# A change to a kernel

A Trainium2 kernel in raw Bass. Each change is traced through the code before it is run; then its result is given, and at the end why.

## The inputs

From the reference program:

~~~python
D_MODEL = 1024
BATCH = 1
SEQ = 1024
DEPTH = 1
DEC_BATCH = 8
DEC_SEQ = 1
PAST_LEN = 2048
PAGE_SIZE = 128
MLA_HEADS = 8
QK_NOPE = 64
QK_ROPE = 32
QK_HEAD = QK_NOPE + QK_ROPE
V_HEAD = 64
Q_LORA = 256
KV_LORA = 256
ROPE_THETA = 10000.0
Q_BLOCK = 128
MLA_SCALE = QK_HEAD ** -0.5
C_CONV = 512
CONV_W = 31
MEM_TOKENS = 256
MEM_HEADS = 4
MEM_HD = 128
MEM_W = MEM_HEADS * MEM_HD
MEM_SCALE = MEM_HD ** -0.5
N_BRANCH = 3
IN_COLS = Q_LORA + KV_LORA + QK_ROPE + 2 * C_CONV + MEM_W + N_BRANCH * D_MODEL
N_EXPERTS = 64
TOP_K = 8
D_EXPERT = 256
D_SHARED = 256
ROUTED_SCALE = 2.5
MOE_BLOCK = 128
EPS = 1e-6
kernel_name = 'mla_conformer_memory_moe_decode_step'
~~~

The reference program's inputs, by name, type and shape:

~~~text
x_prompt: float32 [1, 1024, 1024]
x_sample: float32 [8, 1, 1024]
mem_prompt: float32 [1, 256, 1024]
cache_latent: float32 [1, 160, 128, 256]
cache_krope: float32 [1, 160, 128, 32]
state_conv: float32 [1, 8, 30, 512]
cache_mem_k: float32 [1, 8, 256, 4, 128]
cache_mem_v: float32 [1, 8, 256, 4, 128]
page_table: int32 [8, 16]
g_attn_norm: float32 [1, 1024]
w_in: float32 [1, 1024, 5152]
g_q_lora: float32 [1, 256]
w_uq: float32 [1, 256, 768]
g_q_mla: float32 [1, 96]
g_kv_lora: float32 [1, 256]
w_uk: float32 [1, 256, 8, 64]
w_uv: float32 [1, 256, 8, 64]
g_k_mla: float32 [1, 96]
w_o_mla: float32 [1, 512, 1024]
w_dw: float32 [1, 31, 512]
b_dw: float32 [1, 512]
g_conv_ln: float32 [1, 512]
b_conv_ln: float32 [1, 512]
w_conv_out: float32 [1, 512, 1024]
g_mem_norm: float32 [1, 1024]
w_mem_kv: float32 [1, 1024, 1024]
g_q_mem: float32 [1, 128]
g_k_mem: float32 [1, 128]
w_o_mem: float32 [1, 512, 1024]
w_out: float32 [1, 1024, 1024]
g_ffn_norm: float32 [1, 1024]
w_router: float32 [1, 1024, 64]
b_router: float32 [1, 64]
w_e_gate: float32 [1, 64, 1024, 256]
w_e_up: float32 [1, 64, 1024, 256]
w_e_down: float32 [1, 64, 256, 1024]
w_s_gate: float32 [1, 1024, 256]
w_s_up: float32 [1, 1024, 256]
w_s_down: float32 [1, 256, 1024]
~~~

## The kernel

This version passes the check below. Parts that the changes do not touch are left out, as marked.

~~~python
from contextlib import ExitStack
import numpy as np
import concourse.bass as bass
from concourse import mybir
F32 = mybir.dt.float32
BF16 = mybir.dt.bfloat16
I32 = mybir.dt.int32
ALU = mybir.AluOpType
ACT = mybir.ActivationFunctionType
AX = mybir.AxisListType
P = 128
D = 1024
# ... lines 13 to 15 left out
DB = 8
TOK = SEQ + DB
NHEAD, NOPE, ROPE, VH = 8, 64, 32, 64
# ... lines 19 to 22 left out
KC = CC // P
CW = 31
HIST = CW - 1
MT = 256
MH, MHD = 4, 128
MW = MH * MHD
PAST = 2048
PAGE = 128
NPAGE = PAST // PAGE
# ... lines 32 to 39 left out
SC_MEM = MHD ** -0.5
def spread(ap, n, at=1):
    v = ap.unsqueeze(at)
    shape = list(v.shape)
    shape[at] = n
    return v.broadcast_to(shape)
# ... lines 46 to 58 left out
    def sb(self, name, shape, dt=F32):
        return self.stack.enter_context(self.nc.sbuf_tensor(name, shape, dt))
# ... lines 61 to 85 left out
def stage_front(nc, a, o, keep):
    W2 = 2 * MW
    NMEM = 2
    ROWS_TILES = NMEM + NT + 1
    with Core(nc) as c:
# ... lines 91 to 106 left out
        pT = [c.ps(f"front_pT{i}", 1024) for i in range(2)]
        pK = [c.ps(f"mem_pK{t}") for t in range(NMEM)]
        pV = [c.ps(f"mem_pV{t}") for t in range(NMEM)]
        S = {n: c.sem("p_" + n) for n in """gains_in k_w_in v_w_in next_in squares mean rsq h_ready h_psum hT_ready k_psum v_psum k_out v_ready
            k_step k_mean k_rsq k_ready kT_psum kT_ready stored""".split()}
# ... lines 112 to 286 left out
def stage_tokens(nc, a, o, keep):
    SM = 16
    MEM = NHEAD
# ... lines 290 to 292 left out
    with Core(nc) as c:
# ... lines 294 to 332 left out
        pS = [c.ps(f"pS{i}") for i in range(2)]
# ... lines 334 to 337 left out
        S = {n: c.sem("t_" + n) for n in """gains_in stored proj_psum proj_free lat_mean lat_rsq c_ready
            qk_mean qk_rsq qk_ready act_psum act_free vec_psum vec_free s_psum s_free bias_ready p_ready recip scaled pv_psum o_ready
            o_stored vsteps fill_psum fill_free late_in""".split()}
# ... lines 341 to 398 left out
        with c.block() as block:
# ... lines 400 to 434 left out
            def _(act):
                taken = 0
                def fill_take(t, place):
                    nonlocal taken
                    while 2 * (taken + 1) <= halves_by[t, place]:
                        act.wait_ge(S["fill_psum"], taken + 1)
                        if taken >= 2:
                            act.wait_ge(fill_stored[taken % 2], 16 * (taken // 2))
                        act.activation(staged[taken % 2][:, :], pG[:, 0:GN], ACT.Copy).then_inc(S["fill_free"], 1)
                        taken += 1
                def lat_take(t):
# ... lines 446 to 458 left out
                    act.activation(junk_kv[0:r, :], second[0:r, 0:LORA], ACT.Square, accum_out=ss[0:r, 2:3]).then_inc(S["proj_free"], 1)
# ... lines 460 to 464 left out
                def take_c(t):
                    r = rows_of(t)
                    for u in range(2):
                        fill_take(t - 1, f"c{u}")
                        act.wait_ge(S["act_psum"], act_after["c", t] - 1 + u)
                        act.activation(cT[:, 4 * u:4 * u + 4, 0:r], pA[:, 0:4 * r].rearrange("p (k n) -> p k n", k=4), ACT.Copy).then_inc(S["act_free"], 1)
# ... lines 471 to 474 left out
                def vk_take(t):
                    r = rows_of(t)
                    if t < NT:
                        act.wait_ge(S["proj_psum"], products["v", t])
                        act.activation(V[:, t, :], bank_of["v", t][:, :], ACT.Copy).then_inc(S["proj_free"], 1)
# ... lines 480 to 494 left out
                def exps(t, i):
# ... lines 496 to 498 left out
                    if i == MEM:
                        for m in range(MH):
                            e = act.activation(b[:, m * MT:(m + 1) * MT], b[:, m * MT:(m + 1) * MT], ACT.Exp, bias=nb[:, MEM + m:MEM + m + 1],
                                               scale=SC_MEM, accum_out=ls[:, MEM + m:MEM + m + 1])
# ... lines 503 to 506 left out
                def take_p(t, i):
                    n = order[t, i]
                    for lo, hi, on_act in parts_of(t, i):
                        if on_act:
# ... lines 511 to 513 left out
                            act.activation(PT[n % 2][:, lo:hi, :], pA[:, 0:(hi - lo) * P].rearrange("p (k n) -> p k n", n=P), ACT.Copy).then_inc(S["act_free"], 1)
                def take_o(t, w):
# ... lines 516 to 520 left out
                    act.activation(ob[:, :], pO[:, :], ACT.Copy).then_inc(S["o_ready"], 1)
                    act.wait_ge(S["o_ready"], done)
                    act.dma_start(keep.o_dram[tile, :, w, :], ob[:, :]).then_inc(S["o_stored"], 16)
                def take_q(t):
                    for u in range(2):
                        fill_take(t - 1, ("qk", "qk1")[u])
                        act.wait_ge(S["act_psum"], act_after["q", t] - 1 + u)
                        act.activation(qT[t % 2][:, 4 * u:4 * u + 4, :], pA[0:QH, :].rearrange("p (h n) -> p h n", h=4), ACT.Copy).then_inc(S["act_free"], 1)
# ... lines 529 to 559 left out
            def _(v):
# ... lines 561 to 564 left out
                def lat_norm(t):
# ... lines 566 to 572 left out
                    v.tensor_scalar(n1[0:r, 3:7], ss[0:r, 4:8], 1.0 / MHD, EPS, ALU.mult, ALU.add).then_inc(S["lat_mean"], 1)
# ... lines 574 to 580 left out
                def lat_scale(t):
# ... lines 582 to 587 left out
                    v.tensor_tensor(heads(qmn[0:r, :], MH), heads(qmn[0:r, :], MH), spread(g_qm[0:r, :], MH), ALU.mult).then_inc(S["c_ready"], 1)
# ... lines 589 to 618 left out
                def maximum(t, i):
# ... lines 620 to 624 left out
                    if i == MEM:
                        for m in range(MH):
                            v.wait_ge(S["s_psum"], first + m // 2 + 1)
# ... lines 628 to 633 left out
                        v.tensor_scalar(nb[:, MEM:MEM + MH], mx[:, MEM:MEM + MH], -SC_MEM, None, ALU.mult).then_inc(S["bias_ready"], 1)
                        return
                    parts = parts_of(t, i)
                    for u, (lo, hi, _) in enumerate(parts):
                        w = (hi - lo) * P
                        v.wait_ge(S["s_psum"], first + u + 1)
# ... lines 640 to 647 left out
                def scale(t, i):
# ... lines 649 to 652 left out
                    v.reciprocal(rl[:, at], ls[:, at]).then_inc(S["recip"], 1)
                    v.wait_ge(S["recip"], n + 1)
                    if i == MEM:
                        v.tensor_tensor(heads(b[:, :], MH), heads(b[:, :], MH), spread(rl[:, at], MT, 2), ALU.mult).then_inc(S["scaled"], 1)
# ... lines 657 to 698 left out
            def _(pe):
                filled = 0
                def fill(t, place):
                    nonlocal filled
                    while filled < halves_by[t, place]:
                        u, half = divmod(filled, 2)
                        b, g = divmod(u, 3)
                        if half == 0:
                            pe.wait_ge(fill_w_in[b % 2], 16 * (b // 2) + 16)
                            if u:
                                pe.wait_ge(S["fill_free"], u)
                        for k in range(4 * half, 4 * half + 4):
                            mm = pe.matmul(pG[:, 0:GN], ring[b % 2][:, k, :], keep.hT[:, k, g * GN:(g + 1) * GN], start=k == 0, stop=k == KD - 1)
                        if half == 1:
                            mm.then_inc(S["fill_psum"], 1)
# ... lines 714 to 762 left out
                def scores(t, i):
                    first = scores_before[t, i]
                    if i == MEM:
                        for u in range(2):
# ... lines 767 to 770 left out
                            mm.then_inc(S["s_psum"], 1)
# ... lines 772 to 775 left out
                    for u, (lo, hi, _) in enumerate(parts_of(t, i)):
                        if first + u >= 2:
                            pe.wait_ge(S["s_free"], first + u - 1)
                        pe.matmul(pS[(first + u) % 2][:, 0:(hi - lo) * P], qT[t % 2][:, i, :], kT[:, i, lo * P:hi * P], start=True, stop=True).then_inc(S["s_psum"], 1)
# ... lines 780 to 838 left out
def stage_sample(nc, a, o, keep):
    LC = LORA + 1
    NG = NPAGE // 4
    JH = NPAGE * NHEAD
    MJ = MT // P
    W = 3
    Q = 32
    GN = TOK // 3
    NFILL = 3 * len(LATE_COLUMNS)
    EARLY = 4
    with Core(nc) as c:
# ... lines 850 to 852 left out
        w_uv = c.sb("ws_uv", [P, KL, NHEAD * VH])
        g_k = c.sb("gs_k", [P, QH])
        table = c.sb("pages", [1, DB * NPAGE], I32)
        spare = keep.mergedT[:, :, :].rearrange("p k n -> p (k n)")
        lat = [spare[:, p * NPAGE * LC:(p + 1) * NPAGE * LC].rearrange("p (n l) -> p n l", l=LC) for p in range(2)]
        lat.append(c.sb("lat2", [P, NPAGE, LC])[:, :, :])
        krp = [c.sb(f"krp{p}", [P, NPAGE, ROPE]) for p in range(2)]
        mk = [c.sb(f"mk{p}", [P, MJ, MW]) for p in range(2)]
        mvs = [c.sb(f"mvs{p}", [P, MJ, MW]) for p in range(2)]
        cT = [c.sb(f"cTs{p}", [P, KL, NPAGE * P]) for p in range(2)]
# ... lines 863 to 866 left out
        q_a = c.sb("q_a", [P, KL, DB, Q])
        q_bd = c.sb("q_bd", [P, DB, 4 * NHEAD])
        q_mT = c.sb("q_mT", [P, MH, DB])
        sn = c.sb("sn", [DB, NHEAD])
        snr = c.sb("snr", [1, DB, NHEAD])
# ... lines 872 to 877 stand in the diff
        krT = [c.sb(f"krT{p}", [P, NG, P]) for p in range(2)]
        sq = [c.sb(f"sqs{p}", [P, NHEAD, NOPE]) for p in range(2)]
        ssk = [c.sb(f"ssk{p}", [P, 4, NG, NHEAD]) for p in range(2)]
        sskr = c.sb("sskr", [P, NPAGE])
        half = c.sb("half", [P, 4 * NHEAD])
        rk = [c.sb(f"rk{p}", [P, 4, NG, NHEAD]) for p in range(2)]
        sT = c.sb("sT", [P, 4, P])
        pick = c.sb("pick", [P, NG, NHEAD])
# ... lines 886 to 905 stand in the diff
        pQ, pS, pX, pR = c.ps("pQs"), c.ps("pSs"), c.ps("pXs"), c.ps("pRs")
# ... lines 907 to 913 stand in the diff
            return pK[u % 2 if u < EARLY or u == NFILL - 1 else (u + 1) % 2]
        lat_in = [[c.sem(f"s_lat_in{p}_{g}") for g in range(NG)] for p in range(W)]
        kr_in = [c.sem(f"s_kr_in{p}") for p in range(2)]
# ... lines 917 to 919 left out
        with c.block() as block:
            @block.sync
            def _(sp):
# ... lines 923 to 930 left out
                def page_of(b, n):
                    return sp.value_load(table[0:1, b * NPAGE + n:b * NPAGE + n + 1], min_val=0, max_val=NPHYS - 1)
# ... lines 933 to 936 left out
                def memory(b):
                    sp.dma_start(mk[b % 2][:, :, :], a["cache_mem_k"][0][b].rearrange("(j p) h d -> p j (h d)", p=P)).then_inc(mk_in[b % 2], 16)
                    if b >= 2:
                        sp.wait_ge(S["ctx_psum"], b - 1)
                    sp.dma_start(newb[0:1, b % 2, 0:LORA], keep.ckv[b:b + 1, :]).then_inc(new_in[b % 2], 16)
                    sp.dma_start(mvs[b % 2][:, :, :], a["cache_mem_v"][0][b].rearrange("(j p) h d -> p j (h d)", p=P)).then_inc(mv_in[b % 2], 16)
                for n in range(NPAGE):
                    latent(0, n, page_of(0, n))
                    if n == 3:
                        sp.dma_start(pick[:, :, :], a["k_pick"].rearrange("p (g h) -> p g h", g=NG)).then_inc(S["pick_in"], 16)
# ... lines 947 to 952 left out
                sp.wait_ge(S["fill_psum"], 3)
                late_weights(2)
                for b in range(1, DB):
                    if b >= W:
                        sp.wait_ge(S["ctx_psum"], b - W + 1)
# ... lines 958 to 961 left out
                    for n in range(NPAGE):
# ... lines 963 to 966 left out
                sp.wait_ge(S["fill_psum"], 6)
                late_weights(3)
                sp.wait_ge(S["fill_psum"], 9)
                sp.dma_start(keep.first_w[:, :, :], a["w_in"][0].rearrange("(k p) n -> p k n", p=P)[:, :, C_GATE:C_GATE + P]).then_inc(S["next_in"], 16)
                sp.wait_ge(S["next_in"], 16)
            @block.gpsimd
            def _(pool):
# ... lines 974 to 977 left out
                pool.memset(onesr[:, :], 1.0).then_inc(S["cleared"], 1)
# ... lines 979 to 981 left out
                pool.wait_ge(S["set_v"], 4)
                pool.dma_start(snr[0:1, :, :], sn[:, :]).then_inc(S["set_p"], 16)
                pool.wait_ge(S["cleared"], 9)
                for b in range(DB):
# ... lines 986 to 992 stand in the diff
            def _(act):
                def fill_take(u):
                    b, g = divmod(u, 3)
                    act.wait_ge(S["fill_psum"], u + 1)
                    if u >= 2:
                        act.wait_ge(fill_stored[u % 2], 16 * (u // 2))
                    act.activation(staged[u % 2][:, :], fill_bank(u)[:, 0:GN], ACT.Copy).then_inc(S["fill_free"], 1)
                    act.wait_ge(S["fill_free"], u + 1)
                    act.dma_start(keep.late_dram[b, :, g * GN:(g + 1) * GN], staged[u % 2][:, :]).then_inc(fill_stored[u % 2], 16)
                fill_take(0)
                fill_take(1)
                act.wait_ge(S["set_d"], 1)
                act.activation(w_ukT[:, :, 0:4, :].rearrange("p k h n -> p h k n"), pT[0:NOPE, :].rearrange("p (h k n) -> p h k n", h=4, k=KL), ACT.Copy).then_inc(S["set_a"], 1)
                act.wait_ge(S["set_d"], 2)
                act.activation(w_ukT[:, :, 4:8, :].rearrange("p k h n -> p h k n"), pT[0:NOPE, :].rearrange("p (h k n) -> p h k n", h=4, k=KL), ACT.Copy).then_inc(S["set_a"], 1)
                act.wait_ge(S["set_d"], 3)
                act.activation(q_gT[:, :, :], pR[0:NOPE, 0:NHEAD * DB].rearrange("p (h b) -> p h b", h=NHEAD), ACT.Copy).then_inc(S["set_a"], 1)
                act.activation(q_bd[:, :, :].rearrange("p b e -> p e b"), pS[:, 0:4 * NHEAD * DB].rearrange("p (e b) -> p e b", b=DB), ACT.Copy)
                act.activation(q_mT[:, :, :], pQ[:, 0:MH * DB].rearrange("p (h b) -> p h b", h=MH), ACT.Copy).then_inc(S["set_a"], 1)
                act.wait_ge(S["set_d"], 4)
                act.wait_ge(S["cleared"], 9)
                act.activation(q_a[:, :, :, 0:NHEAD].rearrange("p k b h -> p k h b"), pX[:, 0:KL * NHEAD * DB].rearrange("p (k h b) -> p k h b", k=KL, h=NHEAD),
                               ACT.Copy).then_inc(S["set_a"], 1)
                def take(b, g):
# ... lines 1017 to 1019 left out
                    act.activation(cT[b % 2][:, :, 4 * g * P:4 * (g + 1) * P].rearrange("p k (n q) -> p n k q", n=4), pT[:, :].rearrange("p (n k q) -> p n k q", n=4, k=KL),
                                   ACT.Copy).then_inc(S["cT_ready"], 1)
                def rope_squares(b):
                    act.wait_ge(kr_in[b % 2], 16 * NPAGE * (b // 2 + 1))
# ... lines 1024 to 1035 stand in the diff
                take(0, 0)
                for b in range(DB):
                    for n in range(NPAGE):
                        g = n // 4
                        act.wait_ge(S["kn_psum"], NPAGE * b + n + 1)
                        act.wait_ge(S["ss_ready"], max(0, NPAGE * b + n - 1))
                        act.activation(sq[n % 2][:, :, :], heads(pK[n % 2][:, :], NHEAD), ACT.Square).then_inc(S["sq_ready"], 1)
                        if n % 4 == 1 and g + 1 < NG:
                            take(b, g + 1)
                        if n == 13 and b + 1 < DB:
# ... lines 1046 to 1060 stand in the diff
                    fill_take(u)
                for r in range(2):
                    act.wait_ge(fill_stored[r], 16 * (NFILL // 2))
# ... lines 1064 to 1070 stand in the diff
                v.tensor_tensor(prod, q3, k3, ALU.mult).then_inc(S["set_v"], 1)
                v.wait_ge(S["set_v"], 2)
                for i in range(4):
                    e = v.tensor_copy(q_x[:, i, :, i * ROPE:(i + 1) * ROPE], q3[:, :, NOPE:QH])
                e.then_inc(S["set_v"], 1)
                v.tensor_reduce(sn[:, :], prod, AX.X, ALU.add).then_inc(S["set_v"], 1)
                def rope(b):
                    own = Steps(S["rot_v"], b, 3)
                    cos, sin = keep.cos[:, 0:NPAGE, :], keep.sin[:, 0:NPAGE, :]
                    v.wait_ge(kr_in[b % 2], 16 * NPAGE * (b // 2 + 1))
                    own.mark(v.tensor_tensor(kg, krp[b % 2][:, :, :], spread(g_k[:, NOPE:QH], NPAGE), ALU.mult))
# ... lines 1082 to 1087 left out
                    v.tensor_tensor(krot[:, :, 0:16], kc[:, :, 0:16], ks[:, :, 16:32], ALU.subtract)
# ... lines 1089 to 1092 left out
                    v.tensor_reduce(sskr[:, :], kr2[:, :, :], AX.X, ALU.add).then_inc(S["rot_v"], 1)
                    own.n += 1
                    own.wait(v)
                    v.tensor_scalar(sskr[:, :], sskr[:, :], 1.0 / QH, EPS, ALU.mult, ALU.add).then_inc(S["passed"], 1)
                    own.end()
                def norms(b, g):
                    v.wait_ge(S["ss_ready"], NPAGE * b + 4 * g + 4)
                    v.wait_ge(S["passed"], b + 1)
# ... lines 1101 to 1146 stand in the diff
                        if b >= 2 and n == 0:
                            v.wait_ge(S["r_ready"], NG * (b - 1))
                        v.wait_ge(S["sq_ready"], NPAGE * b + n + 1)
                        v.tensor_reduce(ssk[b % 2][:, n % 4, n // 4, :], sq[n % 2][:, :, :], AX.X, ALU.add).then_inc(S["ss_ready"], 1)
                        if b >= 1 and n == 2:
                            scale(b - 1)
                        if n == (3 if b else 10):
                            rope(b)
                        if b >= 1:
                            if n == 4:
# ... lines 1157 to 1164 stand in the diff
                                finish(b - 1)
                        if n % 4 == 3 and (b >= 1 or n == 15):
                            norms(b, n // 4)
                        if b == 0 and 11 <= n < 14:
# ... lines 1169 to 1178 stand in the diff
            def _(pe):
                I = keep.ident
                I8 = I[0:DB, 0:DB]
                def fill(u):
# ... lines 1183 to 1185 left out
                    if u >= 2:
                        pe.wait_ge(S["fill_free"], u - (u != NFILL - 1))
                    if u == EARLY:
                        pe.wait_ge(S["sq_ready"], NPAGE * DB)
                    for k in range(KD):
                        mm = pe.matmul(fill_bank(u)[:, 0:GN], fill_w[b % 2][:, k, :], keep.hT[:, k, g * GN:(g + 1) * GN], start=k == 0, stop=k == KD - 1)
                    mm.then_inc(S["fill_psum"], 1)
# ... lines 1193 to 1195 left out
                for half_ in range(2):
                    pe.wait_ge(S["set_a"], half_)
                    for h in range(4):
                        for k in range(KL):
                            at = (h * KL + k) * P
                            hh = 4 * half_ + h
                            mm = pe.transpose(pT[0:NOPE, at:at + P], w_uk[:, k, hh * NOPE:(hh + 1) * NOPE], I[:, :])
                    mm.then_inc(S["set_d"], 1)
                pe.wait_ge(S["set_v"], 4)
                for h in range(NHEAD):
                    pe.transpose(pR[0:NOPE, h * DB:(h + 1) * DB], q_g[:, h, :], I8)
                for i in range(4):
                    for h in range(NHEAD):
                        at = (i * NHEAD + h) * DB
                        pe.transpose(pS[:, at:at + DB], q_x[:, i, h, :], I8)
                for h in range(MH):
                    mm = pe.transpose(pQ[:, h * DB:(h + 1) * DB], keep.qmn[0:DB, h * P:(h + 1) * P], I8)
                mm.then_inc(S["set_d"], 1)
                pe.wait_ge(S["set_a"], 3)
                for k in range(KL):
                    for h in range(NHEAD):
                        at = (k * NHEAD + h) * DB
                        mm = pe.matmul(pX[:, at:at + DB], w_ukT[:, k, h, :], q_gT[:, h, :], start=True, stop=True)
                mm.then_inc(S["set_d"], 1)
                def turn(b, g):
                    pe.wait_ge(lat_in[b % W][g], 64 * (b // W + 1))
                    pe.wait_ge(S["cT_ready"], NG * b + g)
                    if g == 1 and b >= 1:
                        pe.wait_ge(S["mkT_ready"], b)
                    for i in range(4):
                        for k in range(KL):
                            mm = pe.transpose(pT[:, (i * KL + k) * P:(i * KL + k + 1) * P], lat[b % W][:, 4 * g + i, k * P:(k + 1) * P], I[:, :])
                    mm.then_inc(S["cT_psum"], 1)
                def page(b, n):
                    pe.wait_ge(S["cT_ready"], NG * b + n // 4 + 1)
                    pe.wait_ge(S["sq_ready"], max(0, NPAGE * b + n - 1))
                    for k in range(KL):
                        mm = pe.matmul(pK[n % 2][:, :], cT[b % 2][:, k, n * P:(n + 1) * P], w_uk[:, k, :], start=k == 0, stop=k == KL - 1)
                    mm.then_inc(S["kn_psum"], 1)
                def turn_memory(b):
# ... lines 1236 to 1253 stand in the diff
                    mm.then_inc(S["q_psum"], 1)
                def to_keys(b):
# ... lines 1256 to 1262 stand in the diff
                        pe.wait_ge(S["pick_in"], 32)
                    by_group = pS[:, 0:JH].rearrange("p (i g h) -> p i g h", i=4, g=NG)
                    for g in range(NG):
                        pe.matmul(by_group[:, :, g, :], krT[b % 2][:, g, :], q_bd[:, b, :], start=True, stop=True)
                    for i in range(4):
# ... lines 1268 to 1289 stand in the diff
                    for i in range(4):
                        for g in range(NG):
# ... lines 1292 to 1306 stand in the diff
                fill(2)
                fill(3)
                turn(0, 0)
                for b in range(DB):
                    for n in range(NPAGE):
                        if b == 0 and n < 2:
                            pe.wait_ge(S["fill_free"], EARLY - 1 + n)
# ... lines 1314 to 1318 left out
                        if b >= 1:
                            if n == 1:
                                to_keys(b - 1)
                            if n == 4:
                                by_key(b - 1)
                            if n == 6:
# ... lines 1325 to 1330 stand in the diff
                                turn_context(b - 1)
                    turn_memory(b)
                    if b == 0:
# ... lines 1334 to 1339 left out
                fill(5)
                by_key(DB - 1)
                fill(6)
# ... lines 1343 to 1348 stand in the diff
                turn_context(DB - 1)
                fill(10)
                pe.wait_ge(S["ctxT_ready"], DB)
                pe.wait_ge(S["uv_in"], 16)
                pe.wait_ge(S["fill_free"], 10)
                for h in range(NHEAD):
                    for k in range(KL):
                        mm = pe.matmul(pK[0][0:DB, h * VH:(h + 1) * VH], ctxT[:, k, h, :], w_uv[:, k, h * VH:(h + 1) * VH], start=k == 0, stop=k == KL - 1)
                mm.then_inc(S["end_psum"], 1)
                fill(11)
                pe.wait_ge(S["end_v"], 1)
                for k in range(4):
                    mm = pe.transpose(pX[:, k * DB:(k + 1) * DB], o_s[:, k * P:(k + 1) * P], I8)
                mm.then_inc(S["end_psum"], 1)
def stage_merge(nc, a, o, keep):
# ... lines 1364 to 1366 left out
    U_C, U_B, U_END = 3 * KD, 6 * KD, 9 * KD
# ... lines 1368 to 1370 left out
    with Core(nc) as c:
# ... lines 1372 to 1393 left out
        pX = c.ps("pSums")
        pMs = pX[:, 0:2 * DB]
        S = {n: c.sem("m_" + n) for n in """small_in state_in cleared o_sample unit_psum sig_ready unit_used gated taps_psum taps_ready
            state_psum state_ready glu_sig glu tap conv_s mean_psum mean_ready centred squares var_psum sqrt_ready recip normed conv_ready
            last_psum last_ready stored state_moved""".split()}
# ... lines 1399 to 1406 left out
        with c.block() as block:
# ... lines 1408 to 1455 left out
            def _(pool):
# ... lines 1457 to 1464 left out
                pool.tensor_copy(oT[:, 1, :, SEQ:TOK], keep.moT_s[:, :, :]).then_inc(S["o_sample"], 1)
# ... lines 1466 to 1470 left out
            def _(act):
# ... lines 1472 to 1476 left out
                act.activation(taps[:, :, :], pM[:, 0:KC * (CW + 3)].rearrange("p (k n) -> p k n", k=KC), ACT.Copy).then_inc(S["taps_ready"], 1)
                for g in range(2):
                    act.wait_ge(S["state_psum"], g + 1)
                    act.activation(hist_s[:, :, 4 * g:4 * g + 4, 0:HIST],
                                   pM[:, 512:992].rearrange("p (k b r) -> p k b r", k=KC, b=4), ACT.Copy).then_inc(S["state_ready"], 1)
                gate_rows(0)
                for u in range(U_END):
# ... lines 1484 to 1493 left out
                    if U_MEAN + 1 <= u < U_MEAN + 1 + KC:
                        i = u - U_MEAN - 1
                        act.wait_ge(S["centred"], i + 1)
                        act.activation(convT[:, i, :], y[:, i, :], ACT.Square).then_inc(S["squares"], 1)
                    if u == U_VAR:
                        act.wait_ge(S["var_psum"], 1)
                        act.activation(mean[:, 0:SEQ], pM[:, :], ACT.Sqrt, scale=1.0 / CC, bias=eps[:, :])
                        act.activation(mean[:, SEQ:TOK], pMs[:, DB:2 * DB], ACT.Sqrt, scale=1.0 / CC, bias=eps[:, :]).then_inc(S["sqrt_ready"], 1)
                    for i in range(KC if u == U_VAR + 4 + KC else 0):
                        act.wait_ge(S["normed"], i + 1)
                        act.activation(convT[:, i, :], y[:, i, :], ACT.Silu, scale=g_ln[:, i:i + 1], bias=b_ln[:, i:i + 1]).then_inc(S["conv_ready"], 1)
            @block.vector
            def _(v):
                v.sem_inc(S["unit_used"], 3)
                v.wait_ge(S["cleared"], 3)
                def conv(first, to):
                    for n in range(first, min(to, NTAP)):
# ... lines 1511 to 1522 left out
                        if j == CW - 1:
                            v.tensor_tensor(prod_s[:, :, :], hist_s[:, i, :, :], spread(taps[:, i, 0:CW], DB), ALU.mult).then_inc(S["conv_s"], 1)
                            v.wait_ge(S["conv_s"], 3 * i + 1)
                            v.tensor_reduce(y[:, i, SEQ:TOK], prod_s[:, :, :], AX.X, ALU.add).then_inc(S["conv_s"], 1)
# ... lines 1527 to 1549 left out
                for u in range(U_END):
# ... lines 1551 to 1553 left out
                    step = (3 if u < KC - 1 else 5 - (u % 5 == 0)) if u < U_C else 4
# ... lines 1555 to 1565 left out
                    if U_MEAN <= u < U_MEAN + KC:
                        i = u - U_MEAN
                        v.tensor_tensor(y[:, i, :], y[:, i, :], mean[:, :], ALU.add).then_inc(S["centred"], 1)
                    if U_VAR + 1 <= u < U_VAR + 4:
                        i = u - U_VAR - 1
                        v.wait_ge(S["sqrt_ready"], 1)
                        v.reciprocal(mean[:, i * GN:(i + 1) * GN], mean[:, i * GN:(i + 1) * GN]).then_inc(S["recip"], 1)
# ... lines 1573 to 1660 left out
def stage_mixer(nc, a, keep):
    NTT = NT + 1
    GN = TOK // 3
    with Core(nc) as c:
# ... lines 1665 to 1670 left out
        before = c.sb("before", [P, P])
# ... lines 1672 to 1707 left out
        pX = [c.ps(f"pXf{p}", 1024) for p in range(2)]
        pT = c.ps("pTf", 1024)
        pR, pC = c.ps("pRf"), c.ps("pCf")
# ... lines 1711 to 1713 left out
        S = {n: c.sem("f_" + n) for n in """router_in shared_in small_in set_p trash_in x2_psum x2_ready squares
            mean rsq h2_ready hT_psum hT_ready route_psum sc_ready steps mask_ready rank_psum tab_ready
            unit_psum silu_ready unit_used count table_filled rec_ready rec_stored rec_done order_ready ranked sd_in""".split()}
# ... lines 1717 to 2071 left out
        S = {n: c.sem("e_" + n) for n in """table_in tables_in rows_ready gi_ready si_ready g_psum u_psum silu_ready h_ready xT_ready y_psum y_act y_vec
            rows_added passed pass_added copied cleared sh_psum sh_added""".split()}
# ... lines 2074 to 2112 left out
                    sp.sem_inc(S["passed"], 1)
# ... lines 2114 to 2119 left out
                    sp.sem_inc(S["passed"], 1)
# ... lines 2121 to 2126 left out
                sp.sem_inc(S["passed"], 1)
                sp.wait_ge(added[1], n * (16 * TAILS) + 16)
                sp.sem_inc(S["passed"], 1)
# ... lines 2130 to 2143 left out
                    pool.sem_inc(S["passed"], 1)
# ... lines 2145 to 2153 left out
                        pool.sem_inc(S["passed"], 1)
# ... lines 2155 to 2161 left out
                    pool.sem_inc(S["passed"], 1)
# ... lines 2163 to 2168 left out
                        pool.sem_inc(S["passed"], 1)
# ... lines 2170 to 2207 left out
                        act.sem_inc(S["passed"], 1)
# ... lines 2209 to 2211 left out
                        act.sem_inc(S["passed"], 1)
# ... lines 2213 to 2260 left out
                    v.sem_inc(S["passed"], 1)
# ... lines 2262 to 2275 left out
                        v.sem_inc(S["passed"], 1)
# ... lines 2277 to 2281 left out
                    v.sem_inc(S["passed"], 1)
# ... lines 2283 to 2302 left out
                    v.sem_inc(S["passed"], 1)
# ... lines 2304 to 2353 left out
                    pe.sem_inc(S["passed"], 1)
# ... lines 2355 to 2358 left out
    keep = Keep()
    keep.o_dram = nc.dram_tensor("attention_out", [NT, P, 2, 4 * P], F32, kind="Internal").ap()
    keep.fill_dram = nc.dram_tensor("raw_columns", [len(FILL_COLUMNS), P, TOK], F32, kind="Internal").ap()
    keep.late_dram = nc.dram_tensor("raw_columns_late", [len(LATE_COLUMNS), P, TOK], F32, kind="Internal").ap()
    keep.h_dram = nc.dram_tensor("tokens_normed", [ROWS, D], F32, kind="Internal").ap()
    keep.acc_dram = nc.dram_tensor("sums", [PASSES * ROWS, D], F32, kind="Internal").ap()
    keep.table = nc.dram_tensor("slot_records", [GR * NE * GT, 2], F32, kind="Internal").ap()
    with Core(nc) as top:
        keep.ident = top.sb("ident", [P, P])
        keep.mhalf = top.sb("minus_half", [P, 16])
        keep.mergedT = top.sb("mergedT", [P, KD, TOK])
# ... lines 2370 to 2373 left out
            keep.moT_s = mid.sb("moT_s", [P, MH, DB])
# ... lines 2375 to 2385 left out
                    keep.mkT = front.sb("mkT", [P, MH, MT])
# ... lines 2387 to 2396 left out
        keep.passes = top.sb("passes", [1, 1], I32)
        keep.order = top.sb("expert_order", [1, NE], I32)
        keep.shT = top.sb("shared_hT", [P, 2, TOK])
        keep.x2 = top.sb("x2", [P, NT, D])
        keep.x2_s = top.sb("x2_sample", [DB, D])
        keep.w_sd = top.sb("w_sd", [P, 2, D])
        stage_mixer(nc, a, keep)
        stage_experts(nc, a, o, keep)
def constants():
# ... lines 2406 to 2411 left out
    made = dict(
# ... lines 2413 to 2416 left out
        pick=np.where(np.arange(32)[None] == (row // 32 * NHEAD + row % 32)[:, None], np.where(row % 32 < NHEAD, 1.0, 0.0)[:, None], 0.0),
        unite=np.where(np.arange(NHEAD)[None] == (row % 32)[:, None], 1.0, 0.0),
        before=np.triu(np.ones((P, P)), 1),
# ... lines 2420 to 2454 left out
~~~

## The check

Each version is built for the chip and then run in the instruction-level simulator with its race detector on. The run must end, and the outputs must be finite and agree with the reference within bounds. A version can fail by a data race, a semaphore race, a deadlock, NaN or inf, wrong values, a read of memory that it has not written, or a refusal by the build. The simulator fills memory that was never written with NaN and refuses most reads of bytes that still belong to an earlier tile.

## Change 1, to the kernel above

~~~diff
--- before.py
+++ after.py
@@ -872,6 +872,7 @@
         kgc = c.sb("kgc", [P, 2, NPAGE, ROPE])
         kg, kc = kgc[:, 0, :, :], kgc[:, 1, :, :]
         prod = heads(kgc[0:DB, :, :, :].rearrange("p w n r -> p (w n r)")[:, 0:NHEAD * QH], NHEAD)
+        o_s = kgc[0:DB, :, :, :].rearrange("p w n r -> p (w n r)")[:, 0:NHEAD * VH]
         ks = c.sb("ks", [P, NPAGE, ROPE])
         kr2 = c.sb("kr2", [P, NPAGE, ROPE])
         krot = c.sb("krot", [P, NPAGE, ROPE])
@@ -886,20 +887,21 @@
         unite = c.sb("unite", [P, NHEAD])
         s = c.sb("s_keys", [P, JH])
         pr = c.sb("p_keys", [P, NPAGE, Q])
-        m1 = c.sb("m1", [P, 2])
-        m2 = c.sb("m2", [1, 2, NHEAD])
-        mb = c.sb("mb", [P, 2, NHEAD])
+        m1 = c.sb("m1", [P, 1])
+        m2 = c.sb("m2", [1, NHEAD])
+        mb = c.sb("mb", [P, NHEAD])
         newb = c.sb("new_b", [1, 2, LC])
         pn0 = c.sb("p_new0", [1, NHEAD])
         pn = c.sb("p_new", [1, Q])
-        mkT = c.sb("mkTs", [P, MJ * MH, P])
-        ms = c.sb("ms", [P, MJ, MH])
+        mkT = c.sb("mkTs", [P, MH, MT])
+        m_col = c.sb("m_col", [P, 4])
+        m_max, m_bias, m_den, m_rden = (m_col[:, i:i + 1] for i in range(4))
+        m_row = c.sb("m_row", [P, MT])
         mp = c.sb("mps", [P, MJ, MH])
-        rsum = c.sb("rsum", [P, MH])
+        m_ctx = c.sb("m_ctx", [P, MHD])
         rden = c.sb("rden", [P, NHEAD])
         ctx = c.sb("ctx", [P, LC])
         ctxT = c.sb("ctxT", [P, KL, NHEAD, DB])
-        o_s = c.sb("o_s", [DB, NHEAD * VH])
         onesr = c.sb("onesr", [P, P])
         pT = c.ps("pTs", 1024)
         pK = [c.ps("pKs0"), c.ps("pKs1")]
@@ -907,7 +909,7 @@
         S = {n: c.sem("s_" + n) for n in """w_in uv_in table_in pick_in set_v set_a set_p set_d cleared zeroed kr_sq rot_v rot_ready krT_psum krT_ready
             cT_psum cT_ready kn_psum sq_ready ss_ready q_psum sT_ready s_psum n_ready r_ready s_ready sT_psum m1_ready m1T_psum m2_ready
             mb_psum centred p_ready ctx_psum den ctx_ready ctxT_psum ctxT_ready mkT_psum mkT_ready ms_psum
-            ms_ready mo_ready end_psum end_v passed fill_psum fill_free next_in""".split()}
+            ms_ready mo_ready mm_ready me_ready mn_ready mT_psum mp_ready mc_ready end_psum end_v passed fill_psum fill_free next_in""".split()}
         fill_in = [c.sem(f"s_fill_in{r}") for r in range(2)]
         fill_stored = [c.sem(f"s_fill_stored{r}") for r in range(2)]
         def fill_bank(u):
@@ -986,7 +988,7 @@
                     for g in range(NG):
                         pool.wait_ge(S["n_ready"], NG * b + g + 1)
                         if g == 0 and b >= 2:
-                            pool.wait_ge(S["s_ready"], 4 * b - 4)
+                            pool.wait_ge(S["s_ready"], 3 * b - 3)
                         pool.tensor_tensor(rk[b % 2][:, :, g, :], ssk[b % 2][:, :, g, :], half[:, :].rearrange("p (j h) -> p j h", h=NHEAD), ALU.pow).then_inc(S["r_ready"], 1)
                 pool.wait_ge(S["set_p"], 16)
             @block.scalar
@@ -1024,12 +1026,16 @@
                     if b >= 1:
                         act.wait_ge(S["rot_v"], 3 * b)
                     act.activation(kr2[:, :, :], krp[b % 2][:, :, :], ACT.Square).then_inc(S["kr_sq"], 1)
+                def memory_exp(b):
+                    act.wait_ge(S["mm_ready"], 2 * b + 2)
+                    if b >= 1:
+                        act.wait_ge(S["mT_psum"], b)
+                    act.activation(m_row[:, :], pS[:, MT:2 * MT], ACT.Exp, scale=SC_MEM, bias=m_bias, accum_out=m_den).then_inc(S["me_ready"], 1)
                 def exps(b):
                     act.wait_ge(S["centred"], b + 1)
                     if b >= 1:
                         act.wait_ge(S["ctx_psum"], b)
                     act.activation(pr[:, :, 0:NHEAD], s[:, :].rearrange("p (j h) -> p j h", h=NHEAD), ACT.Exp, scale=SC_MLA)
-                    act.activation(mp[:, :, :], ms[:, :, :], ACT.Exp, scale=SC_MEM)
                     act.activation(pn[0:1, 0:NHEAD], pn0[:, :], ACT.Exp, scale=SC_MLA).then_inc(S["p_ready"], 1)
                 fill_take(2)
                 fill_take(3)
@@ -1046,15 +1052,19 @@
                             take(b + 1, 0)
                         if n == (2 if b else 9):
                             rope_squares(b)
+                        if n == 4 and b >= 1:
+                            memory_exp(b - 1)
                         if n == 8 and b >= 1:
                             exps(b - 1)
                     act.wait_ge(S["mkT_psum"], b + 1)
-                    act.activation(mkT[:, :, :], pT[:, :].rearrange("p (n q) -> p n q", q=P), ACT.Copy).then_inc(S["mkT_ready"], 1)
+                    act.activation(mkT[:, :, :], pT[:, :].rearrange("p (h n) -> p h n", h=MH), ACT.Copy).then_inc(S["mkT_ready"], 1)
                     act.wait_ge(S["krT_psum"], b + 1)
                     act.activation(krT[b % 2][:, :, :], pR[:, :].rearrange("p (g q) -> p g q", g=NG), ACT.Copy).then_inc(S["krT_ready"], 1)
                     act.wait_ge(S["q_psum"], b + 1)
                     act.activation(sT[:, :, :], pQ[:, :].rearrange("p (n q) -> p n q", q=P), ACT.Copy).then_inc(S["sT_ready"], 1)
-                for u in range(EARLY, EARLY + 4):
+                fill_take(EARLY)
+                memory_exp(DB - 1)
+                for u in range(EARLY + 1, EARLY + 4):
                     fill_take(u)
                 exps(DB - 1)
                 for u in range(EARLY + 4, NFILL):
@@ -1064,7 +1074,7 @@
             @block.vector
             def _(v):
                 v.memset(q_x, 0.0)
-                v.memset(m2[:, :, :], 0.0).then_inc(S["set_v"], 1)
+                v.memset(m2[:, :], 0.0).then_inc(S["set_v"], 1)
                 v.wait_ge(S["w_in"], 32)
                 q3, k3 = heads(keep.qn[0:DB, :], NHEAD), heads(keep.kn[0:DB, :], NHEAD)
                 v.tensor_tensor(q_g[:, :, :], q3[:, :, 0:NOPE], spread(g_k[0:DB, 0:NOPE], NHEAD), ALU.mult)
@@ -1101,46 +1111,55 @@
                     v.scalar_tensor_tensor(ssk[b % 2][:, :, g, :], ssk[b % 2][:, :, g, :], 1.0 / QH, spread(sskr[:, 4 * g:4 * g + 4], NHEAD, 2),
                                            ALU.mult, ALU.add).then_inc(S["n_ready"], 1)
                 def scale(b):
-                    v.wait_ge(S["ms_psum"], b + 1)
+                    v.wait_ge(S["s_psum"], b + 1)
                     if b >= 1:
                         v.wait_ge(S["p_ready"], b)
-                    v.tensor_copy(ms[:, :, :], pX[:, 0:MJ * MH].rearrange("p (j h) -> p j h", j=MJ)).then_inc(S["s_ready"], 1)
+                        v.wait_ge(S["me_ready"], b)
+                    v.tensor_copy(s[:, :], pS[:, 0:JH]).then_inc(S["s_ready"], 1)
+                    v.wait_ge(S["ms_psum"], b + 1)
+                    v.tensor_reduce(m_max, pS[:, MT:2 * MT], AX.X, ALU.max).then_inc(S["mm_ready"], 1)
+                    v.wait_ge(S["s_ready"], 3 * b + 1)
+                    v.tensor_tensor(s[:, :], s[:, :], pX[:, 64:64 + JH], ALU.add).then_inc(S["s_ready"], 1)
+                    v.wait_ge(S["mm_ready"], 2 * b + 1)
+                    v.tensor_scalar(m_bias, m_max, -SC_MEM, None, ALU.mult).then_inc(S["mm_ready"], 1)
                     v.wait_ge(S["r_ready"], NG * b + NG)
-                    v.wait_ge(S["s_psum"], b + 1)
-                    v.tensor_copy(s[:, :], pS[:, 0:JH]).then_inc(S["s_ready"], 1)
-                    v.wait_ge(S["s_ready"], 4 * b + 2)
-                    v.tensor_tensor(s[:, :], s[:, :], pX[:, 64:64 + JH], ALU.add).then_inc(S["s_ready"], 1)
-                    v.wait_ge(S["s_ready"], 4 * b + 3)
+                    v.wait_ge(S["s_ready"], 3 * b + 2)
                     v.tensor_tensor(s[:, :], s[:, :], rk[b % 2][:, :, :, :].rearrange("p i g h -> p (i g h)"), ALU.mult).then_inc(S["s_ready"], 1)
                 def maxima(b):
                     v.wait_ge(S["sT_psum"], b + 1)
-                    v.tensor_reduce(m1[:, 0:1], pR[:, 0:P], AX.X, ALU.max)
-                    v.tensor_reduce(m1[0:MJ * MH, 1:2], pR[0:MJ * MH, P:2 * P], AX.X, ALU.max).then_inc(S["m1_ready"], 1)
+                    v.tensor_reduce(m1[:, :], pR[:, 0:P], AX.X, ALU.max).then_inc(S["m1_ready"], 1)
                 def maximum(b):
                     v.wait_ge(S["m1T_psum"], b + 1)
-                    v.tensor_reduce(m2[0:1, 1, :], pX[0:1, 64:64 + JH].rearrange("p (j h) -> p h j", h=NHEAD), AX.X, ALU.max)
-                    v.tensor_reduce(m2[0:1, 0, 0:MH], pX[0:1, 192:192 + MJ * MH].rearrange("p (j h) -> p h j", h=MH), AX.X, ALU.max).then_inc(S["ms_ready"], 1)
+                    v.tensor_reduce(m2[0:1, :], pX[0:1, 64:64 + JH].rearrange("p (j h) -> p h j", h=NHEAD), AX.X, ALU.max).then_inc(S["ms_ready"], 1)
                     v.wait_ge(S["ms_ready"], 2 * b + 1)
-                    v.tensor_tensor(m2[0:1, 1, :], m2[0:1, 1, :], snr[0:1, b, :], ALU.max).then_inc(S["m2_ready"], 1)
+                    v.tensor_tensor(m2[0:1, :], m2[0:1, :], snr[0:1, b, :], ALU.max).then_inc(S["m2_ready"], 1)
+                def memory_share(b):
+                    v.wait_ge(S["me_ready"], b + 1)
+                    v.reciprocal(m_rden, m_den).then_inc(S["mn_ready"], 1)
+                    v.wait_ge(S["mn_ready"], 2 * b + 1)
+                    v.tensor_scalar(m_row[:, :], m_row[:, :], m_rden, None, ALU.mult).then_inc(S["mn_ready"], 1)
+                def memory_keys(b):
+                    v.wait_ge(S["mT_psum"], b + 1)
+                    if b >= 1:
+                        v.wait_ge(S["ctx_psum"], b)
+                    v.tensor_copy(mp[:, :, :], pR[:, MT:2 * MT].rearrange("p (j h i) -> p j h i", j=MJ, h=MH)[:, :, :, 0]).then_inc(S["mp_ready"], 1)
                 def centre(b):
                     v.wait_ge(S["mb_psum"], b + 1)
-                    v.tensor_copy(mb[:, :, :], pX[:, 256:272].rearrange("p (w h) -> p w h", w=2)).then_inc(S["ms_ready"], 1)
+                    v.tensor_copy(mb[:, :], pX[:, 264:272]).then_inc(S["ms_ready"], 1)
                     v.wait_ge(S["ms_ready"], 2 * b + 2)
-                    v.tensor_tensor(s[:, :].rearrange("p (j h) -> p j h", h=NHEAD), s[:, :].rearrange("p (j h) -> p j h", h=NHEAD), spread(mb[:, 1, :], NPAGE), ALU.subtract)
-                    v.tensor_tensor(ms[:, :, :], ms[:, :, :], spread(mb[:, 0, 0:MH], MJ), ALU.subtract)
-                    v.tensor_tensor(pn0[:, :], snr[0:1, b, :], mb[0:1, 1, :], ALU.subtract).then_inc(S["centred"], 1)
+                    v.tensor_tensor(s[:, :].rearrange("p (j h) -> p j h", h=NHEAD), s[:, :].rearrange("p (j h) -> p j h", h=NHEAD), spread(mb[:, :], NPAGE), ALU.subtract)
+                    v.tensor_tensor(pn0[:, :], snr[0:1, b, :], mb[0:1, :], ALU.subtract).then_inc(S["centred"], 1)
                 def context(b):
                     v.wait_ge(S["ctx_psum"], b + 1)
-                    v.reciprocal(rsum[:, :], pX[:, 320:320 + MH]).then_inc(S["den"], 1)
                     if b >= 1:
                         v.wait_ge(S["ctxT_psum"], b)
                     v.tensor_copy(ctx[:, :], pX[:, 0:LC]).then_inc(S["ctx_ready"], 1)
-                    v.wait_ge(S["den"], 2 * b + 1)
-                    v.tensor_tensor(keep.moT_s[:, :, b], pX[:, 328:328 + MH], rsum[:, :], ALU.mult).then_inc(S["mo_ready"], 1)
+                    v.tensor_copy(m_ctx[:, :], pQ[:, 0:MHD]).then_inc(S["mc_ready"], 1)
                 def finish(b):
                     v.wait_ge(S["ctxT_psum"], b + 1)
                     v.reciprocal(rden[:, :], pX[:, 384:384 + NHEAD]).then_inc(S["den"], 1)
-                    v.wait_ge(S["den"], 2 * b + 2)
+                    v.tensor_copy(keep.moT_s[:, :, b], pX[:, 328:328 + MH]).then_inc(S["mo_ready"], 1)
+                    v.wait_ge(S["den"], b + 1)
                     v.tensor_tensor(ctxT[:, :, :, b], pX[:, 352:368].rearrange("p (k h) -> p k h", k=KL), spread(rden[:, :], KL), ALU.mult).then_inc(S["ctxT_ready"], 1)
                 for b in range(DB):
                     for n in range(NPAGE):
@@ -1157,8 +1176,10 @@
                                 maxima(b - 1)
                             if n == 6:
                                 maximum(b - 1)
+                                memory_share(b - 1)
                             if n == 8:
                                 centre(b - 1)
+                                memory_keys(b - 1)
                             if n == 12:
                                 context(b - 1)
                             if n == 14:
@@ -1169,10 +1190,10 @@
                             norms(b, n - 11)
                     if b == 0:
                         v.wait_ge(S["set_p"], 16)
-                for step in (scale, maxima, maximum, centre, context, finish):
+                for step in (scale, maxima, maximum, memory_share, centre, memory_keys, context, finish):
                     step(DB - 1)
                 v.wait_ge(S["end_psum"], 1)
-                v.tensor_copy(o_s[:, :], pK[0][0:DB, :]).then_inc(S["end_v"], 1)
+                v.tensor_copy(o_s, pK[0][0:DB, :]).then_inc(S["end_v"], 1)
                 v.wait_ge(S["end_psum"], 2)
                 v.tensor_copy(keep.oT_s[:, :, :], pX[:, 0:4 * DB].rearrange("p (k b) -> p k b", k=4)).then_inc(S["end_v"], 1)
             @block.tensor
@@ -1236,18 +1257,20 @@
                     pe.wait_ge(mk_in[b % 2], 16 * (b // 2 + 1))
                     pe.wait_ge(S["cT_ready"], min(NG * b + NG + 1, NG * DB))
                     for n in range(MJ * MH):
-                        mm = pe.transpose(pT[:, n * P:(n + 1) * P], mk[b % 2][:, n // MH, (n % MH) * P:(n % MH + 1) * P], I[:, :])
+                        mm = pe.transpose(pT[:, n * P:(n + 1) * P], mk[b % 2][:, n % MJ, (n // MJ) * P:(n // MJ + 1) * P], I[:, :])
                     mm.then_inc(S["mkT_psum"], 1)
                 def turn_rope(b):
                     pe.wait_ge(S["rot_ready"], b + 1)
                     if b >= 1:
                         pe.wait_ge(S["m1_ready"], b)
+                        pe.wait_ge(S["mp_ready"], b)
                     for g in range(NG):
                         mm = pe.transpose(pR[:, g * P:(g + 1) * P], krot[:, 4 * g:4 * g + 4, :].rearrange("p n r -> p (n r)"), I[:, :])
                     mm.then_inc(S["krT_psum"], 1)
                 def scores(b):
                     if b >= 1:
                         pe.wait_ge(S["sT_ready"], b)
+                        pe.wait_ge(S["mc_ready"], b)
                     for k in range(KL):
                         for g in range(NG):
                             mm = pe.matmul(pQ[Q * g:Q * g + Q, :], q_a[:, k, b, :], cT[b % 2][:, k, g * 512:(g + 1) * 512], start=k == 0, stop=k == KL - 1)
@@ -1256,7 +1279,7 @@
                     pe.wait_ge(S["krT_ready"], b + 1)
                     pe.wait_ge(S["sT_ready"], b + 1)
                     if b >= 1:
-                        pe.wait_ge(S["s_ready"], 4 * b)
+                        pe.wait_ge(S["s_ready"], 3 * b)
                         pe.wait_ge(S["ctxT_ready"], b)
                         pe.wait_ge(S["mo_ready"], b)
                     else:
@@ -1268,22 +1291,27 @@
                         mm = pe.matmul(pX[:, 64 + i * 32:64 + (i + 1) * 32], sT[:, i, :], pick[:, :, :].rearrange("p g h -> p (g h)"), start=True, stop=True)
                     mm.then_inc(S["s_psum"], 1)
                     pe.wait_ge(S["mkT_ready"], b + 1)
-                    for n in range(MJ * MH):
-                        mm = pe.matmul(pX[:, n:n + 1], mkT[:, n, :], q_mT[:, n % MH, b:b + 1], start=True, stop=True)
+                    if b >= 1:
+                        pe.wait_ge(S["me_ready"], b)
+                    for h in range(MH):
+                        mm = pe.matmul(pS[Q * h:Q * h + Q, MT:2 * MT], q_mT[:, h, b:b + 1].broadcast_to([P, Q]), mkT[:, h, :], start=True, stop=True)
                     mm.then_inc(S["ms_psum"], 1)
                 def by_key(b):
-                    pe.wait_ge(S["s_ready"], 4 * b + 4)
+                    pe.wait_ge(S["s_ready"], 3 * b + 3)
                     if b + 1 < DB:
                         pe.wait_ge(S["krT_ready"], b + 1)
-                    pe.transpose(pR[:, 0:P], s[:, :], I[:, :])
-                    pe.transpose(pR[0:MJ * MH, P:2 * P], ms[:, :, :].rearrange("p j h -> p (j h)"), I[:, :]).then_inc(S["sT_psum"], 1)
+                    pe.transpose(pR[:, 0:P], s[:, :], I[:, :]).then_inc(S["sT_psum"], 1)
                 def by_head(b):
                     pe.wait_ge(S["m1_ready"], b + 1)
-                    pe.transpose(pX[0:1, 64:64 + JH], m1[:, 0:1], I[:, :])
-                    pe.transpose(pX[0:1, 192:192 + MJ * MH], m1[0:MJ * MH, 1:2], I[0:MJ * MH, 0:MJ * MH]).then_inc(S["m1T_psum"], 1)
+                    pe.transpose(pX[0:1, 64:64 + JH], m1[:, :], I[:, :]).then_inc(S["m1T_psum"], 1)
                 def share_maximum(b):
                     pe.wait_ge(S["m2_ready"], b + 1)
-                    pe.matmul(pX[:, 256:272], onesr[0:1, :], m2[0:1, :, :].rearrange("p w h -> p (w h)"), start=True, stop=True).then_inc(S["mb_psum"], 1)
+                    pe.matmul(pX[:, 264:272], onesr[0:1, :], m2[0:1, :], start=True, stop=True).then_inc(S["mb_psum"], 1)
+                def turn_share(b):
+                    pe.wait_ge(S["mn_ready"], 2 * b + 2)
+                    for n in range(MJ):
+                        mm = pe.transpose(pR[:, MT + n * P:MT + (n + 1) * P], m_row[:, n * P:(n + 1) * P], I[:, :])
+                    mm.then_inc(S["mT_psum"], 1)
                 def contexts(b):
                     pe.wait_ge(S["p_ready"], b + 1)
                     pe.wait_ge(mv_in[b % 2], 16 * (b // 2 + 1))
@@ -1292,15 +1320,16 @@
                             pe.matmul(pX[Q * g:Q * g + Q, 0:LC], pr[:, i * NG + g, :], lat[b % W][:, 4 * g + i, :], start=i == 0, stop=i == 3 and g > 0)
                     pe.wait_ge(new_in[b % 2], 16 * (b // 2 + 1))
                     pe.matmul(pX[0:Q, 0:LC], pn[0:1, :], newb[:, b % 2, :], start=False, stop=True)
+                    pe.wait_ge(S["mp_ready"], b + 1)
+                    pe.wait_ge(S["sT_ready"], b + 1)
                     for n in range(MJ):
-                        pe.matmul(pX[:, 320:320 + MH], onesr[:, :], mp[:, n, :], start=n == 0, stop=n == MJ - 1)
-                    for h in range(MH):
-                        for n in range(MJ):
-                            mm = pe.matmul(pX[:, 328 + h:329 + h], mvs[b % 2][:, n, h * P:(h + 1) * P], mp[:, n, h:h + 1], start=n == 0, stop=n == MJ - 1)
+                        for h in range(MH):
+                            mm = pe.matmul(pQ[Q * h:Q * h + Q, 0:MHD], mp[:, n, h:h + 1].broadcast_to([P, Q]), mvs[b % 2][:, n, h * P:(h + 1) * P], start=n == 0, stop=n == MJ - 1)
                     mm.then_inc(S["ctx_psum"], 1)
                 def turn_context(b):
                     pe.wait_ge(S["ctx_ready"], b + 1)
-                    pe.wait_ge(S["mo_ready"], b + 1)
+                    pe.wait_ge(S["mc_ready"], b + 1)
+                    pe.matmul(pX[:, 328:328 + MH], m_ctx[:, :], pick[:, :, 0], start=True, stop=True)
                     for k in range(KL):
                         pe.matmul(pX[:, 352 + k * NHEAD:352 + (k + 1) * NHEAD], ctx[:, k * P:(k + 1) * P], unite[:, :], start=True, stop=True)
                     pe.matmul(pX[:, 384:384 + NHEAD], ctx[:, LORA:LC].broadcast_to([P, P]), unite[:, :], start=True, stop=True).then_inc(S["ctxT_psum"], 1)
@@ -1325,6 +1354,7 @@
                                 by_head(b - 1)
                             if n == 7:
                                 share_maximum(b - 1)
+                                turn_share(b - 1)
                             if n == 10:
                                 contexts(b - 1)
                             if n == 13:
@@ -1343,6 +1373,7 @@
                 by_head(DB - 1)
                 fill(7)
                 share_maximum(DB - 1)
+                turn_share(DB - 1)
                 fill(8)
                 contexts(DB - 1)
                 fill(9)
~~~

### Trace

1. The diff, hunk by hunk.
- `o_s` becomes a view of `kgc`.
- `m1`, `m2`, `mb` lose their memory half. `ms` and `rsum` go. `m_col`, `m_row`, `m_ctx` arrive, and `mkT` becomes `[P, MH, MT]`.
- Six semaphores are added: `mm_ready me_ready mn_ready mT_psum mp_ready mc_ready`.
- The `s_ready` stride falls from 4 to 3 per `b` (pool, `to_keys`, `by_key`).
- ACT gains `memory_exp`, reading `pS[:, MT:2 * MT]`. The tail fills are split around it.
- DVE: `scale` is reordered, and `memory_share` and `memory_keys` are new. `context` reads `pQ`; `finish` writes `moT_s`.
- PE: memory scores go to `pS[:, 256:512]`, the share is turned into `pR[:, 256:512]`, the memory context goes to `pQ[:, 0:128]`, and its turn goes to `pX[:, 328:332]`.

2. `o_s` on `kgc`. Is anything in `kgc` still live when it is written? `v.tensor_copy(o_s, pK[0][0:DB, :])` waits for `end_psum` 1, which follows `ctxT_ready` 8. `rope(7)` used `kg` and `kc` during trip `b=7`, and the rotated keys passed through `krT_ready` 8 before `to_keys(7)`. `prod` was consumed during setup. PE's later read waits for `end_v` 1. Closed.

3. Layouts. `mk[b % 2][:, n % MJ, (n // MJ) * P:...]` puts n=0,1 as head 0, keys 0..255, matching `"p (h n) -> p h n"`. The score matmul has K=128, M=32, N=256 and outputs at partitions 0, 32, 64 and 96: legal column tiles. The transposed share has columns `32h+i`, and `[:, :, :, 0]` of the `(j h i)` view keeps i=0, giving `[P, 2, 4]` for `mp`. For `m_ctx`, `pick[:, :, 0]` has a one where column 8g meets row 32g, so it selects one row per head. Values are right.

4. Accumulation in `contexts`: n is the outer loop and h the inner, with `start=n == 0`. Do the four open groups clear each other in `pQ`? Each h owns its own quadrant, and the Trainium skill's PSUM page makes the zero region bank × written quadrants. Groups in different quadrants are independent, so n=1 adds correctly.

5. Counts. `scale` raises `s_ready` three times: for b=0, 1, 2, 3; for b=7, 22, 23, 24. `by_key(7)` waits for 24, and `to_keys(b)` for 3b. Pool at b=2 waits for 3, which is `scale(0)` finished. `mm_ready` rises twice per b, and `memory_exp(7)` waits for 16. `mn_ready` rises twice, and `turn_share(7)` waits for 16. `den` now rises once, and `finish(b)` waits for b+1. `ms_ready` still rises twice, in `maximum` and `centre`. All agree.

6. Does a cycle arise? Middle trip b=3: PE runs `to_keys(2)` at n=1, DVE runs `scale(2)` at n=2, ACT runs `memory_exp(2)` at n=4, DVE shares at n=6, PE turns at n=7, DVE takes `mp` at n=8, and PE runs `contexts(2)` at n=10. In `scale`, the second `mm_ready` comes before the `r_ready` wait. In the tail, `fill(6)` needs `fill_free` 5, which ACT gives by `fill_take(EARLY)` before it blocks in `memory_exp(7)`. `fill(7)` needs 6, which follows `memory_exp(7)`, and that needs only `to_keys(7)` and `scale(7)`. No cycle appears in the printed lines.

7. Bank `pR`. `turn_share` writes 256:512 after `mn_ready`, and PE has already waited for `m1_ready` in `by_head`, so the `maxima` read is over. `memory_keys` reads it, and `turn_rope` next writes `pR` only after `mp_ready`. Closed.

8. Bank `pQ`. `contexts` waits for `sT_ready` b+1, so ACT's read is done; `scores` waits for `mc_ready` b. Closed.

9. Bank `pS`: `pS[:, 0:JH]` and `pS[:, MT:2 * MT]` are bytes 0..511 and 1024..2047 of one 2 KiB bank, in all quadrants. PE order in `to_keys`: key scores to `pS`, then `pX` ending in `mm.then_inc(S["s_psum"], 1)`, then `mkT_ready` and `me_ready` waits, then four matmuls into `pS[:, MT:2 * MT]`, then `ms_psum`. DVE order in `scale`: `v.wait_ge(S["s_psum"], b + 1)`, then `v.tensor_copy(s[:, :], pS[:, 0:JH])`, and only then `v.wait_ge(S["ms_psum"], b + 1)`. Can DVE read the bank while PE writes its other half? Before the change, `scale` waited for `ms_psum` first, and the memory matmuls went to `pX`.

10. Steady trips of step 9. `scale(b - 1)` at n=2 comes after `v.wait_ge(S["sq_ready"], NPAGE * b + n + 1)`, for b=1 a wait for 19. ACT raises that after `kn_psum` 19, raised by the matmul of `page(1, 2)`. The page calls in the loop are left out; if `page(b, n)` stands in its own trip n, it follows `to_keys(0)` of n=1. The TensorE page says matmuls complete in program order, so the memory matmuls have finished by then. Steady trips close on that reading.

11. The tail of step 9. `for step in (scale, ...): step(DB - 1)` runs after the loop, with no page behind `to_keys(7)`. That call's own line is left out, but it must stand before `by_key(DB - 1)`, and it waits for `sT_ready` 8, raised after ACT's last page. DVE's earlier waits therefore order nothing after `to_keys(7)`; its only gate is `s_psum` 8. When that count arrives, PE's remaining waits are `mkT_ready` 8, already raised because ACT raises it before `sT_ready` 8, and `me_ready` 7, raised in trip 7. PE goes straight into four 256-column matmuls on `pS` while DVE copies `pS[:, 0:128]`. The `r_ready` and `p_ready` waits concern other work. Nothing orders the two accesses.

12. Severity of step 11: the PSUM page says TensorE writing and VectorE reading one bank × quadrant at once raises `PSUM_COLLISION`, even at disjoint columns, and asks for ordering by bank.

13. Remaining `pS` reader: `memory_exp(b)` reads after `mm_ready` 2b+2, with both DVE reads done. The next `by_group` write waits for `ctxT_ready`, which descends from `me_ready` through the share and the context. Closed.

14. Forecast: values, counts and slots close. One fault remains, on the last sample: the DVE copy of `pS[:, 0:JH]` in `scale(7)` against PE's memory scores in the same bank, both released by the same moment. A bank conflict is the expected first failure. The remaining doubt is whether disjoint columns of one bank are flagged.

Verdict before the run: it fails with a data race (chance of passing: 17 in 100).

### Result

The version failed with a data race.

~~~text
PsumBankConflict: PSUM bank conflict (core 0): DVE READ(pSs) and the earlier PE WRITE(pSs) both use PSUM bank 5, partitions 0-31, and nothing orders them: the earlier instruction is PE instruction #2949 and engine DVE is only synchronized with PE instructions through #2948.
Prior Instruction I-11205 :  PE Matmult wait:S[s_me_ready]>=7 out=[dt.float32@pSs_set+256:[[512, 32], [1, 256]]] in=[dt.float32@mkTs_set:[[1024, 128], [1, 256]], dt.float32@q_mT_set+7:[[32, 128], [0, 32]]] start_tensor_calc=True stop_tensor_calc=True tile_size=(128, 32) tile_position=(0, 0) 
Current Instruction I-9514 : DVE TensorCopy wait:S[s_me_ready]>=7 out=[dt.float32@s_keys_set:[[128, 128], [1, 128]]] in=[dt.float32@pSs_set:[[512, 128], [1, 128]]]  update:S[s_s_ready]++1
~~~

## Trying a fix

Step 11 found it: `q_mT_set+7` and both `s_me_ready>=7` waits place PE #2949, head 0 at `pSs_set+256`, and DVE I-9514 in sample 7. DVE knows PE only through #2948. The bank read must wait for `ms_psum`; only `scale` reads early.

~~~diff
--- before.py
+++ after.py
@@ -1116,6 +1116,6 @@
                         v.wait_ge(S["p_ready"], b)
                         v.wait_ge(S["me_ready"], b)
+                    v.wait_ge(S["ms_psum"], b + 1)
                     v.tensor_copy(s[:, :], pS[:, 0:JH]).then_inc(S["s_ready"], 1)
-                    v.wait_ge(S["ms_psum"], b + 1)
                     v.tensor_reduce(m_max, pS[:, MT:2 * MT], AX.X, ALU.max).then_inc(S["mm_ready"], 1)
                     v.wait_ge(S["s_ready"], 3 * b + 1)
~~~

`ms_psum` b+1 sits on the last head's matmul, so all four writes precede the copy. PE reaches it needing `mkT_ready` b+1 and `me_ready` b, neither of which depends on `scale(b)`, so no cycle arises. No count or space changes. The printed users of `pR`, `pQ` and `pX` wait across engines. The remaining risk is a second fault in the left-out lines or in the values, which the stop at this conflict may have hidden. Chance of passing: 88 in 100.

The patched version passed the check.

The run confirms that with the `ms_psum` wait ahead of the copy no conflict is reported, no second fault shows and the outputs agree; the patched version was not run on a chip. The patch cures the fault by ordering the bank read behind the last memory matmul. It gives up only the overlap of the copy of `pS[:, 0:JH]` with the memory matmuls; the rest of the change stays.

## Why change 1 failed

The rule that decides the case is in the PSUM page: two engines must be kept apart by bank and quadrant, not by address. Before the change the memory scores went to `pX`, and `scale` waited for `ms_psum` first, so no matmul could still be writing `pS` during the copy.

One wait on `ms_psum` covers all four matmuls, because its increment sits on the last of them and the TensorE page has matmuls complete in program order. By the PSUM page a chip would be harmed if the two overlap: `PSUM_COLLISION` and mostly wrong data for the reader; not run.

The trace in hindsight. The forecast was right, by the true cause. Step 11 decided it.

Step 11 names `s_psum` 8 as the only gate. The code also places waits for `p_ready` 7 and `me_ready` 7 before the copy, and the message prints the latter. DVE is past both counts by then: `memory_share(6)` waited for `me_ready` 7, and `context(6)` waited for `ctx_psum` 7, which follows `p_ready` 7. Neither wait covers the memory matmuls of b=7, so the finding stands.

Step 10 rested on the left-out page calls; a first report at b=7 agrees with its reading. The result settles step 14's doubt: disjoint columns of one bank are flagged. The patched version's pass supports the closures of steps 2 to 8 and 13, for the simulator only.

To carry over. When a matmul output moves into a PSUM bank that another engine already reads, check that each such read in a quadrant the matmuls write is ordered against that burst, either after its last write or before its first. Include the iteration after the loop, where later work no longer supplies the order.
